# A change to a kernel

A Trainium2 kernel in Tile. Each change is traced through the code before it is run; then its result is given, and at the end why.

## The inputs

From the reference program:

~~~python
D_MODEL = 2048
BATCH = 1
SEQ = 256
DEPTH = 2
POOL_WINDOWS = (2, 4, 8, 16)
N_POOL_GROUPS = len(POOL_WINDOWS)
POOL_GROUP_DIM = D_MODEL // N_POOL_GROUPS
HEAD_DIM = 128
N_HEADS = D_MODEL // HEAD_DIM
DILATED_BRANCHES = ((128, 1), (512, 4), (2048, 16))
ATTN_BLOCK = 128
D_FF = 128 * ((8 * D_MODEL // 3 + 127) // 128)
CONV_WIDTH = 3
N_A_LAYERS = DEPTH // 2
N_B_LAYERS = DEPTH - N_A_LAYERS
DEEPNORM_ALPHA = (2.0 * DEPTH) ** 0.25
DEEPNORM_BETA = (8.0 * DEPTH) ** -0.25
LN_EPS = 1e-5
NEG_INF = -1e30
kernel_name = "yoco_pool_dilated_attn_convffn_deepnorm"
_drawn_inputs = setup_inputs
def setup_inputs(seed: int = 0) -> dict:
    key = jax.random.key(seed)
    ks = jax.random.split(key, 20)
    f32 = jnp.float32
    D, G, C, F = D_MODEL, N_POOL_GROUPS, POOL_GROUP_DIM, D_FF
    def nrm(k, shape, scale):
        return jax.random.normal(k, shape, f32) * scale
    return {
        "x": nrm(ks[0], (BATCH, SEQ, D), 1.0),
        "pool_w_in": nrm(ks[1], (N_A_LAYERS, D, D), D ** -0.5),
        "pool_w_grp": nrm(ks[2], (N_A_LAYERS, G, C, C), C ** -0.5),
        "pool_scale": 1.0 + nrm(ks[3], (N_A_LAYERS, D), 0.1),
        "pool_w_out": nrm(ks[4], (N_A_LAYERS, D, D), D ** -0.5 * DEEPNORM_BETA),
        "attn_w_q": nrm(ks[5], (N_B_LAYERS, D, D), D ** -0.5),
        "attn_w_o": nrm(ks[6], (N_B_LAYERS, D, D), D ** -0.5 * DEEPNORM_BETA),
        "shared_w_k": nrm(ks[7], (D, D), D ** -0.5),
        "shared_w_v": nrm(ks[8], (D, D), D ** -0.5 * DEEPNORM_BETA),
        "ffn_w_up": nrm(ks[9], (DEPTH, D, 2 * F), D ** -0.5 * DEEPNORM_BETA),
        "ffn_conv_w": nrm(ks[10], (DEPTH, CONV_WIDTH, 2 * F), CONV_WIDTH ** -0.5),
        "ffn_conv_b": nrm(ks[11], (DEPTH, 2 * F), 0.02),
        "ffn_w_down": nrm(ks[12], (DEPTH, F, D), F ** -0.5 * DEEPNORM_BETA),
        "ln1_g": 1.0 + nrm(ks[13], (DEPTH, D), 0.02),
        "ln1_b": nrm(ks[14], (DEPTH, D), 0.02),
        "ln2_g": 1.0 + nrm(ks[15], (DEPTH, D), 0.02),
        "ln2_b": nrm(ks[16], (DEPTH, D), 0.02),
    }
def setup_inputs(seed=0):
    import zlib
    import numpy as np
    out = dict(_drawn_inputs(seed))
    spreads = {}
    factors = {'ffn_conv_b': 8.0}
    for name, (base, spread) in spreads.items():
        noise = np.random.default_rng([zlib.crc32(name.encode()), seed]).standard_normal(out[name].shape)
        drawn = base * np.exp(spread * noise) if base else spread * noise
        out[name] = __import__('jax').numpy.asarray(drawn.astype(out[name].dtype))
    for name, factor in factors.items():
        out[name] = (out[name] * factor).astype(out[name].dtype)
    return out
~~~

## The kernel

This version passes the check below.

~~~python
import math
from contextlib import ExitStack
import concourse.bass as bass
import concourse.tile as tile
from concourse import mybir
from concourse._compat import with_exitstack
from concourse.masks import make_identity
F32 = mybir.dt.float32
F32R = mybir.dt.float32r
I32 = mybir.dt.int32
AF = mybir.ActivationFunctionType
OP = mybir.AluOpType
AX = mybir.AxisListType
D = 2048
T = 256
P = 128
NQ = 4
FF = 5504
NF = FF // P
ALPHA = 4.0 ** 0.25
EPS = 1e-5
SP_AHEAD = 3
LD_AHEAD = 5
NEG = -1e30
@with_exitstack
def trunk(ctx: ExitStack, tc: tile.TileContext, x, pool_w_in, pool_w_grp, pool_scale, pool_w_out,
          attn_w_q, attn_w_o, shared_w_k, shared_w_v, ffn_w_up, ffn_conv_w, ffn_conv_b, ffn_w_down,
          ln1_g, ln1_b, ln2_g, ln2_b, out):
    nc = tc.nc
    V, A, PE = nc.vector, nc.scalar, nc.tensor
    ctx.enter_context(tc.manual_schedule())
    const = ctx.enter_context(tc.tile_pool(name="const", bufs=1))
    rawp = ctx.enter_context(tc.tile_pool(name="rawp", bufs=2))
    wp = ctx.enter_context(tc.tile_pool(name="wp", bufs=SP_AHEAD + 1))
    xcp = ctx.enter_context(tc.tile_pool(name="xcp", bufs=7))
    hp = ctx.enter_context(tc.tile_pool(name="hp", bufs=5))
    lnp = ctx.enter_context(tc.tile_pool(name="lnp", bufs=1))
    psp = ctx.enter_context(tc.tile_pool(name="psp", bufs=8, space=bass.MemoryType.PSUM))
    def bank(nm):
        return psp.tile([P, 512], F32, name=nm, tag="ps")
    units = []
    state = {"loaded": 0, "split": 0, "done": 0}
    raw, wh, wl = {}, {}, {}
    pending = []
    def pieces(i, nk):
        return [slice(k, k + 1) for k in range(nk)] if i < 3 else [slice(0, nk)]
    def do_load(i):
        src = units[i][0]
        nk, n = src.shape[0] // P, src.shape[1]
        raw[i] = rawp.tile([P, nk, n], F32, name=f"raw{i}", tag="raw")
        rows = src.rearrange("(k p) n -> p k n", p=P)
        for s in pieces(i, nk):
            nc.sync.dma_start(raw[i][:, s], rows[:, s])
    def do_split(i):
        r = raw.pop(i)
        shape = [P, r.shape[1], r.shape[2]]
        wh[i] = wp.tile(shape, F32R, name=f"wh{i}", tag="wh")
        wl[i] = wp.tile(shape, F32R, name=f"wl{i}", tag="wl")
        for s in pieces(i, r.shape[1]):
            A.copy(wh[i][:, s], r[:, s])
            V.tensor_tensor(wl[i][:, s], r[:, s], wh[i][:, s].bitcast(F32), OP.subtract)
    def ahead(i):
        while state["loaded"] < min(len(units), i + LD_AHEAD + 1):
            do_load(state["loaded"])
            state["loaded"] += 1
        n = min(i, SP_AHEAD)
        while state["split"] < min(len(units), i + n + 1):
            do_split(state["split"])
            state["split"] += 1
    def later(n, fn):
        if n == 0:
            fn()
        else:
            pending.append([n, fn])
    def run_units(upto):
        while state["done"] < upto:
            i = state["done"]
            ahead(i)
            _, mm, post = units[i]
            mm(wh.pop(i), wl.pop(i))
            ready = [p for p in pending if p[0] <= 1]
            rest = [p for p in pending if p[0] > 1]
            for p in rest:
                p[0] -= 1
            pending[:] = rest
            for p in ready:
                p[1]()
            if post is not None:
                post()
            state["done"] += 1
    XW = T + 2
    def mm_quad(xq, ps, first, last, mode, mid):
        def go(h, l):
            nk, nb = h.shape[1], h.shape[2] // P
            order = [(k, m) for k in range(nk) for m in range(nb)]
            if last:
                order = [(k, m) for m in range(nb) for k in range(nk)]
            if first:
                for m in range(nb):
                    ps.append(bank("acc"))
            q = xq()
            n = XW if mode == "x" else T
            for i, (k, m) in enumerate(order):
                c = slice(m * P, (m + 1) * P)
                st, sp = first and k == 0, last and k == nk - 1
                if mode == "ab":
                    PE.matmul(ps[m], h[:, k, c], q[:, k, :, :T], start=st, stop=False)
                    PE.matmul(ps[m][:, :T], l[:, k, c], q[:, k, 0, :T], start=False, stop=sp)
                else:
                    PE.matmul(ps[m][:, :n], h[:, k, c], q[:, k, 0, :n], start=st, stop=False)
                    PE.matmul(ps[m][:, :n], h[:, k, c], q[:, k, 1, :n], start=False, stop=False)
                    PE.matmul(ps[m][:, :n], l[:, k, c], q[:, k, 0, :n], start=False, stop=sp)
                if mid is not None and i == 7:
                    mid()
        return go
    def group(w, r0s, c0, ncol, xqs, post, mode="ab", mids=()):
        ps = []
        for j, (r0, nr) in enumerate(r0s):
            last = j == len(r0s) - 1
            units.append((w[r0:r0 + nr, c0:c0 + ncol],
                          mm_quad(xqs[j], ps, j == 0, last, mode, mids[j] if j < len(mids) else None),
                          (lambda: post(ps)) if last else None))
    def group_tm(w, r0s, c0, ncol, xqs, post, apart=False):
        ps, held = [], []
        def go_t(h, l, q, t, j):
            nk = h.shape[1]
            s = slice(t * P, t * P + P)
            for k in range(nk):
                xh, xl = q[:, k, 0, s], q[:, k, 1, s]
                PE.matmul(ps[t], xh, h[:, k, :], start=j == 0 and k == 0, stop=False)
                PE.matmul(ps[t], xh, l[:, k, :], start=False, stop=False)
                PE.matmul(ps[t], xl, h[:, k, :], start=False, stop=j == len(r0s) - 1 and k == nk - 1)
        def mk(j):
            def go(h, l):
                if j == 0:
                    ps.extend([bank("t0"), bank("t1")])
                held.append((h, l, xqs[j]()))
                if not apart:
                    for t in range(2):
                        go_t(*held[j], t, j)
                    return
                go_t(*held[j], 0, j)
                if j == len(r0s) - 1:
                    post(0, ps[0])
                    for i in range(j + 1):
                        go_t(*held[i], 1, i)
            return go
        def done():
            for t in range(1 if apart else 0, 2):
                post(t, ps[t])
        for j, (r0, nr) in enumerate(r0s):
            units.append((w[r0:r0 + nr, c0:c0 + ncol], mk(j), done if j == len(r0s) - 1 else None))
    def quad_tile(nm):
        return xcp.tile([P, 4, 2, XW], F32R, name=nm, tag="xc")
    def lo_part(dst, src, n):
        V.tensor_tensor(dst[:, 0:n, 1, :T], src, dst[:, 0:n, 0, :T].bitcast(F32), OP.subtract)
    def split_act(dst, src):
        n = src.shape[1]
        A.copy(dst[:, 0:n, 0, :T], src)
        lo_part(dst, src, n)
    rows4 = [(512 * j, 512) for j in range(4)]
    pools = {}
    H, XC, XP, ST = {}, {}, {}, {}
    vec, cvec = [], []
    ident = const.tile([P, P], F32, name="ident")
    ones = const.tile([P, P], F32, name="ones")
    ones4 = const.tile([P, P], F32, name="ones4")
    epst = const.tile([P, 1], F32, name="epst")
    inv = const.tile([P, 1, 16], F32, name="inv")
    cnt = const.tile([P, 3, P], F32, name="cnt")
    negm = const.tile([P, 3, P], F32, name="negm")
    xsrcs = [lambda j=j: XC[j] for j in range(4)]
    psrcs = [lambda j=j: XP[j] for j in range(4)]
    def resid_add(c, first):
        def post(ps):
            for m in range(4):
                y = H[c][:, m, :]
                if first:
                    V.scalar_tensor_tensor(y, y, ALPHA, ps[m][:, :T], op0=OP.mult, op1=OP.add)
                else:
                    V.tensor_tensor(y, y, ps[m][:, :T], OP.add)
            for m in range(4):
                y = H[c][:, m, :]
                V.tensor_tensor(y, y, ps[m][:, T:], OP.add)
        return post
    def resid_last(c, first, lay, which, after):
        def post(ps):
            for m in range(4):
                y = H[c][:, m, :]
                if first and c == 0:
                    V.scalar_tensor_tensor(y, y, ALPHA, ps[m][:, :T], op0=OP.mult, op1=OP.add)
                else:
                    V.tensor_tensor(y, y, ps[m][:, :T], OP.add)
                if c == 3 and m % 2 == 1:
                    square(3, m - 1)
            if c == 0:
                later(1, lambda: shift(first, lay, which))
            elif c < 3:
                later(1, lambda: stats(c))
                later(2, lambda: xp(c, lay, which))
            else:
                folds(3)
                xp(3, lay, which)
                later(1, lambda: chain(ps[0], lay, which, after))
        return post
    def square(q, m):
        if m == 0:
            ST["sq"] = lnp.tile([P, 4, T], F32, name="sq", tag="sq")
        A.activation(ST["sq"][:, m:m + 2], H[q][:, m:m + 2], AF.Square)
    def fold(src, acc, nm):
        t2 = lnp.tile([P, 2, T], F32, name="fold2", tag="fold2")
        V.tensor_tensor(t2, src[:, 0:2, :], src[:, 2:4, :], OP.add)
        t1 = lnp.tile([P, T], F32, name=nm, tag="f1" if acc is not None else nm)
        V.tensor_tensor(t1, t2[:, 0, :], t2[:, 1, :], OP.add)
        if acc is None:
            return t1
        V.tensor_tensor(acc, acc, t1, OP.add)
        return acc
    def folds(q):
        ST["S"] = fold(H[q], ST["S"], "S")
        ST["Q"] = fold(ST["sq"], ST["Q"], "Q")
    def stats(q):
        square(q, 0)
        square(q, 2)
        folds(q)
    def shift(first, lay, which):
        s = fold(H[0], None, "S")
        ps = bank("shift")
        PE.matmul(ps[:, :T], ones4, s, start=True, stop=True)
        cs = lnp.tile([P, 1, T], F32, name="cs", tag="cs")
        A.copy(cs[:, 0, :], ps[:, :T])
        cb = cs.to_broadcast([P, 4, T])
        ST["S"] = ST["Q"] = None
        def pre(q):
            if first:
                V.scalar_tensor_tensor(H[q], H[q], ALPHA, cb, op0=OP.mult, op1=OP.subtract)
            else:
                V.tensor_tensor(H[q], H[q], cb, OP.subtract)
        def one():
            V.tensor_tensor(H[0], H[0], cb, OP.subtract)
            pre(1)
            stats(0)
        def two():
            xp(0, lay, which)
            pre(2)
            pre(3)
        later(1, one)
        later(2, two)
    def xp(q, lay, which):
        g0 = 32 * which
        XP[q] = t = quad_tile("xp")
        for m in range(4):
            g = vec[lay][:, g0 + 4 * q + m:g0 + 4 * q + m + 1]
            A.activation(t[:, m, 0, :T], H[q][:, m, :], AF.Copy, scale=g)
            V.scalar_tensor_tensor(t[:, m, 1, :T], H[q][:, m, :], g, t[:, m, 0, :T].bitcast(F32),
                                   op0=OP.mult, op1=OP.subtract)
        gb = vec[lay][:, g0:g0 + 32].rearrange("p (s k) -> p k s", s=2)[:, 4 * q:4 * q + 4]
        V.tensor_copy(t[:, :, 0, T:], gb)
        V.tensor_tensor(t[:, :, 1, T:], gb, t[:, :, 0, T:].bitcast(F32), OP.subtract)
    def chain(ps, lay, which, after):
        PE.matmul(ps[:, :T], ones, ST["S"], start=True, stop=True)
        PE.matmul(ps[:, T:], ones, ST["Q"], start=True, stop=True)
        msq = lnp.tile([P, T], F32, name="m2", tag="f1")
        A.activation(msq, ps[:, :T], AF.Square)
        mc = lnp.tile([P, 1, T], F32, name="mc", tag="S")
        A.copy(mc[:, 0, :], ps[:, :T])
        var = lnp.tile([P, T], F32, name="var", tag="Q")
        V.tensor_tensor(var, ps[:, T:], msq, OP.subtract)
        A.activation(var, var, AF.Sqrt, bias=epst)
        rs = lnp.tile([P, 1, T], F32, name="rs", tag="cs")
        mr = lnp.tile([P, T], F32, name="mr", tag="mr")
        ST["rs"], ST["mr"] = rs, mr
        mb, rb = mc.to_broadcast([P, 4, T]), rs.to_broadcast([P, 4, T])
        g0 = 32 * which
        def norm(q):
            V.tensor_tensor(H[q], H[q], mb, OP.subtract)
            V.tensor_tensor(H[q], H[q], rb, OP.mult)
        def affine(q):
            XC[q] = quad_tile("xc")
            for m in range(4):
                j = 4 * q + m
                A.activation(H[q][:, m, :], H[q][:, m, :], AF.Identity,
                             scale=vec[lay][:, g0 + j:g0 + j + 1], bias=vec[lay][:, g0 + 16 + j:g0 + 17 + j])
            A.copy(XC[q][:, :, 0, :T], H[q])
        def lo(q):
            lo_part(XC[q], H[q], 4)
            if after is not None:
                later(4, lambda: after(q))
        def one():
            V.reciprocal(rs[:, 0, :], var)
            V.tensor_tensor(mr, mc[:, 0, :], rs[:, 0, :], OP.mult)
            norm(0)
        later(1, one)
        for q in range(4):
            later(2 + q, lambda q=q: affine(q))
            if q < 3:
                later(2 + q, lambda q=q: norm(q + 1))
            later(3 + q, lambda q=q: lo(q))
    def norm_evac(ps, nb, tmp, dst):
        wgb = lnp.tile([P, 4, 2], F32, name="wgb", tag="wgb", bufs=2)
        for m in range(nb):
            A.copy(wgb[:, m, :], ps[m][:, T:XW])
        ts = []
        for m in range(nb):
            t = tmp()
            V.tensor_tensor(t, ps[m][:, :T], ST["rs"][:, 0, :], OP.mult)
            ts.append(t)
        for m in range(nb):
            V.scalar_tensor_tensor(ts[m], ST["mr"], wgb[:, m, 0:1], ts[m], op0=OP.mult, op1=OP.subtract)
            A.activation(dst(m), ts[m], AF.Identity, scale=-1.0, bias=wgb[:, m, 1:2])
    def turns(mark, n):
        a, b = units[mark:mark + n], units[mark + n:mark + 2 * n]
        units[mark:mark + 2 * n] = a[:n - 1] + b[:n - 1] + a[n - 1:] + b[n - 1:]
    def add_resid(w, rows, srcs, first):
        for c in range(4):
            group(w, rows, 512 * c, 512, srcs, resid_add(c, first))
    def add_last(w, rows, srcs, first, lay, which, after=None):
        for c in range(4):
            group(w, rows, 512 * c, 512, srcs, resid_last(c, first, lay, which, after), mode="a")
    PADW = 16
    pooled_q, mixed_q = {}, {}
    def pool_post(g):
        def post(ps):
            pp = pools["pool"]
            w = 2 << g
            p = pools["pb"][g % 2]
            for m in range(4):
                A.copy(p[:, m, PADW:], ps[m][:, :T])
            cur, lo, sh = p, 0, 1
            while sh < w:
                nxt = pp.tile([P, 4, PADW + T], F32, name="sw", tag="sw", bufs=2)
                V.tensor_tensor(nxt[:, :, lo + sh:], cur[:, :, lo + sh:], cur[:, :, lo:PADW + T - sh], OP.add)
                cur, lo, sh = nxt, lo + sh, 2 * sh
            po = pp.tile([P, 4, T], F32, name="po", tag="po")
            n = w - 1
            e = pp.tile([P, 4, 16], F32, name="edge", tag="edge", bufs=2)
            V.tensor_tensor(e[:, :, :n], cur[:, :, PADW:PADW + n], inv[:, :, :n].to_broadcast([P, 4, n]), OP.mult)
            V.tensor_tensor(po[:, :, :n], e[:, :, :n], p[:, :, PADW:PADW + n], OP.subtract)
            V.scalar_tensor_tensor(po[:, :, n:], cur[:, :, PADW + n:], 1.0 / w, p[:, :, PADW + n:],
                                   op0=OP.mult, op1=OP.subtract)
            pooled_q[g] = quad_tile("pooled")
            split_act(pooled_q[g], po)
        return post
    def grp_post(g):
        def post(ps):
            mixed_q[g] = t = quad_tile("mixed")
            for m in range(4):
                sc = vec[0][:, 64 + 4 * g + m:65 + 4 * g + m]
                A.activation(t[:, m, 0, :T], ps[m][:, :T], AF.Copy, scale=sc)
                V.scalar_tensor_tensor(t[:, m, 1, :T], ps[m][:, :T], sc, t[:, m, 0, :T].bitcast(F32),
                                       op0=OP.mult, op1=OP.subtract)
        return post
    XIN = {}
    def x_quad(q):
        xin = XIN
        H[q] = hp.tile([P, 4, T], F32, name="h", tag="h")
        XC[q] = quad_tile("xc")
        for half in range(2):
            ps = bank("xT")
            for kk in range(2):
                for t in range(2):
                    k = 2 * half + kk
                    PE.transpose(ps[:, kk * T + t * P:kk * T + t * P + P], xin[q, t][:, k * P:(k + 1) * P], ident)
            pv2 = ps.rearrange("p (k t) -> p k t", k=2)
            s = slice(2 * half, 2 * half + 2)
            A.copy(XC[q][:, s, 0, :T], pv2)
            V.tensor_tensor(XC[q][:, s, 1, :T], pv2, XC[q][:, s, 0, :T].bitcast(F32), OP.subtract)
            A.copy(H[q][:, s, :], pv2)
    def add_in(g, mids=()):
        group(pool_w_in[0], rows4, 512 * g, 512, xsrcs, pool_post(g), mode="a", mids=mids)
    def add_grp(g):
        group(pool_w_grp[0, g], [(0, 512)], 0, 512, [lambda: pooled_q[g]], grp_post(g), mode="a")
    marks = []
    add_in(3, mids=[lambda q=q: x_quad(q) for q in (1, 2, 3)])
    add_in(2)
    add_grp(3)
    add_in(1)
    add_grp(2)
    add_in(0)
    add_grp(1)
    mark = len(units)
    add_last(pool_w_out[0], [(512 * j, 512) for j in (3, 2, 1, 0)], [lambda j=j: mixed_q[j] for j in (3, 2, 1, 0)],
             True, 0, 0)
    outs = units[mark:]
    del units[mark:]
    units.extend(outs[:2])
    add_grp(0)
    units.extend(outs[2:])
    marks.append(len(units))
    def ffn(lay):
        w_up, w_dn = ffn_w_up[lay], ffn_w_down[lay]
        gq, gates = {}, {}
        def pads():
            u = pools["ffn"].tile([P, 4, 2 + T], F32, name="u", tag="t4")
            V.memset(u[:, :, 0:2], 0.0)
            return u
        def evac(ps, nb, xmode):
            fp = pools["ffn"]
            u = pads()
            def tmp():
                return fp.tile([P, T], F32, name="ut", tag="t1", bufs=4)
            if xmode:
                norm_evac(ps, nb, tmp, lambda m: u[:, m, 2:])
                return u
            for m in range(nb):
                t = tmp()
                A.copy(t, ps[m][:, T:])
                V.tensor_tensor(u[:, m, 2:], ps[m][:, :T], t, OP.add)
            return u
        def conv(u, blk0, nb):
            cv = cvec[lay]
            c = pools["ffn"].tile([P, 4, T], F32, name="c", tag="t4")
            for m in range(nb):
                j = blk0 + m
                A.activation(c[:, m, :], u[:, m, 2:], AF.Identity, scale=cv[:, 2, j:j + 1], bias=cv[:, 3, j:j + 1])
            for i in (1, 0):
                for m in range(nb):
                    j = blk0 + m
                    V.scalar_tensor_tensor(c[:, m, :], u[:, m, i:i + T], cv[:, i, j:j + 1], c[:, m, :],
                                           op0=OP.mult, op1=OP.add)
            return c
        def gate_post(q, nb, xmode):
            def post(ps):
                u = evac(ps, nb, xmode)
                def two():
                    c = conv(u, 4 * q, nb)
                    def three():
                        s = u[:, :nb, 2:]
                        A.activation(s, c[:, :nb], AF.Sigmoid)
                        V.tensor_tensor(c[:, :nb], s, c[:, :nb], OP.mult)
                        gates[q] = c
                    later(1, three)
                later(1, two)
            return post
        def val_post(q, nb, xmode):
            def post(ps):
                u = evac(ps, nb, xmode)
                c = conv(u, NF + 4 * q, nb)
                def two():
                    s = gates.pop(q)
                    V.tensor_tensor(s[:, :nb], s[:, :nb], c[:, :nb], OP.mult)
                    gq[q] = quad_tile("g")
                    split_act(gq[q], s[:, :nb])
                later(1, two)
            return post
        def up(q):
            nb = min(4, NF - 4 * q)
            x0 = q == 0
            group(w_up, rows4, 512 * q, nb * P, psrcs if x0 else xsrcs, gate_post(q, nb, x0),
                  mode="x" if x0 else "ab")
            group(w_up, rows4, FF + 512 * q, nb * P, psrcs if x0 else xsrcs, val_post(q, nb, x0),
                  mode="x" if x0 else "ab")
        def down(qs, last=False):
            rows = [(512 * q, min(512, FF - 512 * q)) for q in qs]
            srcs = [lambda q=q: gq[q] for q in qs]
            mark = len(units)
            if lay == 1:
                for c in range(4):
                    group_tm(w_dn, rows, 512 * c, 512, srcs, tm_post(c, last), apart=last and c == 3)
            elif last:
                add_last(w_dn, rows, srcs, False, 0, 1)
            else:
                add_resid(w_dn, rows, srcs, qs[0] == 0)
            turns(mark, len(rows))
        for a, b in ((0, 3), (3, 6), (6, 8), (8, 11)):
            for q in range(a, b):
                up(q)
            down(range(a, b), b == 11)
    HT = {}
    def to_tokens(q):
        v = hp.tile([P, 4, T], F32, name="ht", tag="h").rearrange("p a t -> p (a t)").rearrange("p (t c) -> p t c", t=2)
        for t in range(2):
            ps = bank("hT")
            for m in range(4):
                PE.transpose(ps[:, m * P:(m + 1) * P], H[q][:, m, t * P:(t + 1) * P], ident)
            A.activation(v[:, t, :], ps, AF.Copy, scale=ALPHA)
        HT[q] = v
    def tm_post(c, last):
        def post(t, ps):
            y = HT[c][:, t, :]
            V.tensor_tensor(y, y, ps, OP.add)
            if not last:
                return
            if c == 0 and t == 0:
                ST["bn"] = lnp.tile([P, 2, 4, 6], F32, name="bn", tag="bn")
            V.bn_stats(ST["bn"][:, t, c, :], y)
            if c == 2 and t == 1:
                for nm, w in (("g", ln2_g), ("b", ln2_b)):
                    r = rawp.tile([P, 4, 512], F32, name=nm, tag="raw")
                    nc.sync.dma_start(r.rearrange("p a c -> p (a c)"), w[1:2, :].to_broadcast([P, D]))
                    ST[nm] = r
            if c == 3:
                mv = lnp.tile([P, 4], F32, name="mv", tag="mv", bufs=2)
                V.bn_aggr(mv[:, 0:2], ST["bn"][:, t])
                A.activation(mv[:, 2:3], mv[:, 1:2], AF.Sqrt, bias=epst)
                V.reciprocal(mv[:, 3:4], mv[:, 2:3])
                for cc in range(4):
                    z = HT[cc][:, t, :]
                    V.scalar_tensor_tensor(z, z, mv[:, 0:1], ST["g"][:, cc, :], op0=OP.subtract, op1=OP.mult)
                    V.scalar_tensor_tensor(z, z, mv[:, 3:4], ST["b"][:, cc, :], op0=OP.mult, op1=OP.add)
                    nc.sync.dma_start(out[0, t * P:(t + 1) * P, 512 * cc:512 * cc + 512], z)
        return post
    ffn(0)
    marks.append(len(units))
    scale = 1.0 / math.sqrt(P)
    qk, pr, oq, pT, vts = {}, {}, {}, {}, {}
    def v_post(c):
        def post(t, ps):
            if t == 0:
                vts[c] = pools["attn"].tile([P, 2, 512], F32, name="vt", tag="vt", bufs=2)
                A.copy(vts[c][:, 0, :], ps)
            else:
                V.tensor_copy(vts[c][:, 1, :], ps)
                later(1, lambda: transposes(c))
                later(2, lambda: outputs(c))
        return post
    def qk_post(nm, hq):
        def post(ps):
            ap = pools["attn"]
            o = ap.tile([P, 4, T], F32, name=nm, tag=nm)
            qk[nm] = o
            def tmp():
                return ap.tile([P, T], F32, name="qt", tag="t1", bufs=4)
            if hq == 0:
                norm_evac(ps, 4, tmp, lambda m: o[:, m, :])
            else:
                for m in range(4):
                    t = tmp()
                    A.copy(t, ps[m][:, T:])
                    V.tensor_tensor(o[:, m, :], ps[m][:, :T], t, OP.add)
            if nm == "q":
                later(1, lambda: scores(hq, range(0, 2)))
                later(2, lambda: scores(hq, range(2, 4)))
        return post
    def scores(hq, ms):
        ap = pools["attn"]
        for m in ms:
            ps = bank("s")
            q, k = qk["q"][:, m, :], qk["k"][:, m, :]
            PE.matmul(ps[:, 0:P], q[:, :P], k[:, :P], start=True, stop=True)
            PE.matmul(ps[:, P:3 * P], q[:, P:], k, start=True, stop=True)
            s = ap.tile([P, 3, P], F32, name="p", tag="p", bufs=4)
            sf, nf, cf = (t.rearrange("p a b -> p (a b)") for t in (s, negm, cnt))
            V.scalar_tensor_tensor(sf, ps[:, :3 * P], scale, nf, op0=OP.mult, op1=OP.add)
            mx = ap.tile([P, 6], F32, name="mx", tag="mx", bufs=4)
            parts = ((0, slice(0, P)), (1, slice(P, 3 * P)))
            for t, sl in parts:
                V.tensor_reduce(mx[:, t:t + 1], sf[:, sl], AX.X, OP.max)
            V.tensor_scalar(mx[:, 2:4], mx[:, 0:2], -1.0, None, op0=OP.mult)
            for t, sl in parts:
                A.activation(sf[:, sl], sf[:, sl], AF.Exp, bias=mx[:, 2 + t:3 + t])
            pr[hq, m] = (s, mx)
        for m in ms:
            s, mx = pr[hq, m]
            sf, cf = (t.rearrange("p a b -> p (a b)") for t in (s, cnt))
            for t, sl in parts:
                V.scalar_tensor_tensor(sf[:, sl], sf[:, sl], 1.0, cf[:, sl], op0=OP.mult, op1=OP.mult,
                                       accum_out=mx[:, 4 + t:5 + t])
            V.reciprocal(mx[:, 0:2], mx[:, 4:6])
            for t, sl in parts:
                V.tensor_scalar(sf[:, sl], sf[:, sl], mx[:, t:t + 1], None, op0=OP.mult)
    def transposes(hq):
        for m in range(4):
            ps = bank("pT")
            s, _ = pr.pop((hq, m))
            for i in range(3):
                PE.transpose(ps[:, i * P:(i + 1) * P], s[:, i, :], ident)
            t = pools["attn"].tile([P, 3 * P], F32, name="pTs", tag="pT", bufs=4)
            A.copy(t, ps[:, :3 * P])
            pT[hq, m] = t
    def outputs(hq):
        oq[hq] = quad_tile("o")
        vt = vts.pop(hq)
        for m in range(4):
            hd = slice(m * P, (m + 1) * P)
            ps = bank("o")
            t = pT.pop((hq, m))
            PE.matmul(ps[:, :T], vt[:, 0, hd], t[:, :T], start=True, stop=False)
            PE.matmul(ps[:, P:T], vt[:, 1, hd], t[:, T:], start=False, stop=True)
            A.copy(oq[hq][:, m, 0, :T], ps[:, :T])
            V.tensor_tensor(oq[hq][:, m, 1, :T], ps[:, :T], oq[hq][:, m, 0, :T].bitcast(F32), OP.subtract)
    for hq in range(4):
        x0 = hq == 0
        group(shared_w_k, rows4, 512 * hq, 512, psrcs if x0 else xsrcs, qk_post("k", hq), mode="x" if x0 else "ab")
        group(attn_w_q[0], rows4, 512 * hq, 512, psrcs if x0 else xsrcs, qk_post("q", hq), mode="x" if x0 else "ab")
        group_tm(shared_w_v, rows4, 512 * hq, 512, xsrcs, v_post(hq))
    add_last(attn_w_o[0], rows4, [lambda j=j: oq[j] for j in range(4)], True, 1, 0, after=to_tokens)
    marks.append(len(units))
    ffn(1)
    marks.append(len(units))
    with tc.tile_pool(name="start", bufs=1) as stp:
        for q in range(NQ):
            for t in range(2):
                XIN[q, t] = stp.tile([P, 512], F32, name=f"xin{q}{t}")
                nc.sync.dma_start(XIN[q, t], x[0, t * P:(t + 1) * P, 512 * q:512 * q + 512])
            if q < 2:
                do_load(q)
                state["loaded"] = q + 1
        make_identity(nc, ident)
        V.memset(ones, 1.0 / D)
        V.memset(ones4, 4.0 / D)
        V.memset(epst, EPS)
        for c in range(16):
            nc.gpsimd.memset(inv[:, :, c:c + 1], 1.0 / (c + 1))
        vrow, crow = [], []
        for l in range(2):
            n = 80 if l == 0 else 64
            r = stp.tile([80, P], F32, name=f"vrow{l}")
            for j, w in enumerate((ln1_g, ln1_b, ln2_g, ln2_b)):
                nc.gpsimd.dma_start(r[16 * j:16 * j + 16], w[l].rearrange("(k p) -> k p", p=P))
            if l == 0:
                nc.gpsimd.dma_start(r[64:80], pool_scale[0].rearrange("(k p) -> k p", p=P))
            vrow.append((r, n))
            cr = stp.tile([2 * NF, 4, P], F32, name=f"crow{l}")
            nc.gpsimd.dma_start(cr[:, 0:3, :], ffn_conv_w[l].rearrange("j (k p) -> k j p", p=P))
            nc.gpsimd.dma_start(cr[:, 3, :], ffn_conv_b[l].rearrange("(k p) -> k p", p=P))
            crow.append(cr)
        x_quad(0)
        def late_consts():
            for l in range(2):
                r, n = vrow[l]
                ps = bank("vT")
                PE.transpose(ps[:, :n], r[:n], ident[:n, :n])
                t = const.tile([P, 80], F32, name=f"vec{l}")
                A.copy(t[:, :n], ps[:, :n])
                vec.append(t)
                ps = bank("cT")
                for j in range(4):
                    PE.transpose(ps[:, 128 * j:128 * j + 2 * NF], crow[l][:, j, :], ident[:2 * NF, :2 * NF])
                t = const.tile([P, 4, 2 * NF], F32, name=f"cv{l}")
                A.copy(t, ps.rearrange("p (j c) -> p j c", j=4)[:, :, :2 * NF])
                cvec.append(t)
        run_units(3)
        late_consts()
    with tc.tile_pool(name="pool", bufs=1) as pp:
        pools["pool"] = pp
        pools["pb"] = [pp.tile([P, 4, PADW + T], F32, name=f"pb{i}") for i in range(2)]
        for b in pools["pb"]:
            V.memset(b[:, :, :PADW], 0.0)
        def masks():
            dist = pp.tile([P, 3, P], F32, name="dist")
            for i in range(3):
                nc.gpsimd.iota(dist[:, i, :], pattern=[[-1, P]], base=P * (i == 1), channel_multiplier=1,
                               allow_small_or_imprecise_dtypes=True)
            idist = pp.tile([P, 3, P], I32, name="idist")
            im = pp.tile([P, 3, P], I32, name="im")
            fm = pp.tile([P, 3, P], F32, name="fm")
            V.tensor_copy(idist, dist)
            V.tensor_scalar(cnt, dist, float(P), None, op0=OP.is_le)
            for dil in (4, 16):
                V.tensor_scalar(im, idist, dil - 1, None, op0=OP.bitwise_and)
                V.tensor_copy(fm, im)
                V.scalar_tensor_tensor(cnt, fm, 0.0, cnt, op0=OP.is_equal, op1=OP.add)
            V.scalar_tensor_tensor(cnt, dist, 0.0, cnt, op0=OP.is_ge, op1=OP.mult)
            V.tensor_scalar(negm, cnt, 0.0, NEG, op0=OP.is_equal, op1=OP.mult)
        later(7, masks)
        run_units(marks[0])
    with tc.tile_pool(name="ffn0", bufs=4) as fp:
        pools["ffn"] = fp
        run_units(marks[1])
    with tc.tile_pool(name="attn", bufs=1) as ap:
        pools["attn"] = ap
        run_units(marks[2])
    with tc.tile_pool(name="ffn1", bufs=4) as fp:
        pools["ffn"] = fp
        run_units(marks[3])
_INS = ["x", "pool_w_in", "pool_w_grp", "pool_scale", "pool_w_out", "attn_w_q", "attn_w_o", "shared_w_k",
        "shared_w_v", "ffn_w_up", "ffn_conv_w", "ffn_conv_b", "ffn_w_down", "ln1_g", "ln1_b", "ln2_g", "ln2_b"]
_OUTS = [((1, 256, 2048), "float32")]
def kernel(**inputs):
    import numpy as _np
    import concourse.bacc as _bacc
    import concourse.tile as _tile
    from concourse import mybir as _mybir
    from concourse.bass_utils import run_bass_kernel_spmd as _run
    nc = _bacc.Bacc("TRN2", target_bir_lowering=False, num_devices=1)
    arrays, args = {}, []
    for name in _INS:
        a = _np.ascontiguousarray(inputs[name])
        arrays[f"in_{name}_dram"] = a
        args.append(nc.dram_tensor(f"in_{name}_dram", a.shape, _mybir.dt.from_np(a.dtype), kind="ExternalInput").ap())
    for i, (shape, dtype) in enumerate(_OUTS):
        dt = _mybir.dt.from_np(_np.dtype(dtype))
        args.append(nc.dram_tensor(f"out_{i}_dram", shape, dt, kind="ExternalOutput").ap())
    with _tile.TileContext(nc) as tc:
        trunk(tc, *args)
    r = _run(nc, [arrays], core_ids=[0])
    got = tuple(r.results[0][f"out_{i}_dram"] for i in range(len(_OUTS)))
    return got[0]
~~~

## The check

Each version is built for the chip and then run in the instruction-level simulator with its race detector on. The run must end, and the outputs must be finite and agree with the reference within bounds. A version can fail by a data race, a semaphore race, a deadlock, NaN or inf, wrong values, a read of memory that it has not written, or a refusal by the build. The simulator fills memory that was never written with NaN and refuses most reads of bytes that still belong to an earlier tile. Tile gives a tile its slot at its first write; tiles of one tag take their slots in the order in which the code first writes them, while other ready work may be reordered; a deadlock over slots is found when the kernel is built.

## Change 1, to the kernel above

~~~diff
--- before.py
+++ after.py
@@ -30,7 +30,7 @@
     V, A, PE = nc.vector, nc.scalar, nc.tensor
     ctx.enter_context(tc.manual_schedule())
     const = ctx.enter_context(tc.tile_pool(name="const", bufs=1))
-    rawp = ctx.enter_context(tc.tile_pool(name="rawp", bufs=2))
+    rawp = ctx.enter_context(tc.tile_pool(name="rawp", bufs=3))
     wp = ctx.enter_context(tc.tile_pool(name="wp", bufs=SP_AHEAD + 1))
     xcp = ctx.enter_context(tc.tile_pool(name="xcp", bufs=7))
     hp = ctx.enter_context(tc.tile_pool(name="hp", bufs=5))
@@ -63,7 +63,7 @@
         while state["loaded"] < min(len(units), i + LD_AHEAD + 1):
             do_load(state["loaded"])
             state["loaded"] += 1
-        n = min(i, SP_AHEAD)
+        n = 0 if i < 3 else SP_AHEAD
         while state["split"] < min(len(units), i + n + 1):
             do_split(state["split"])
             state["split"] += 1
@@ -194,14 +194,16 @@
                 if c == 3 and m % 2 == 1:
                     square(3, m - 1)
             if c == 0:
-                later(1, lambda: shift(first, lay, which))
+                s = fold(H[0], None, "S")
+                later(2, lambda: shift(s, first, lay, which))
             elif c < 3:
-                later(1, lambda: stats(c))
-                later(2, lambda: xp(c, lay, which))
+                n = 3 if c == 1 and not first else 1
+                later(n, lambda: stats(c))
+                later(n + 1, lambda: xp(c, lay, which))
             else:
                 folds(3)
                 xp(3, lay, which)
-                later(1, lambda: chain(ps[0], lay, which, after))
+                later(2, lambda: chain(ps[0], lay, which, after))
         return post
     def square(q, m):
         if m == 0:
@@ -223,8 +225,7 @@
         square(q, 0)
         square(q, 2)
         folds(q)
-    def shift(first, lay, which):
-        s = fold(H[0], None, "S")
+    def shift(s, first, lay, which):
         ps = bank("shift")
         PE.matmul(ps[:, :T], ones4, s, start=True, stop=True)
         cs = lnp.tile([P, 1, T], F32, name="cs", tag="cs")
@@ -300,14 +301,13 @@
         wgb = lnp.tile([P, 4, 2], F32, name="wgb", tag="wgb", bufs=2)
         for m in range(nb):
             A.copy(wgb[:, m, :], ps[m][:, T:XW])
-        ts = []
-        for m in range(nb):
-            t = tmp()
-            V.tensor_tensor(t, ps[m][:, :T], ST["rs"][:, 0, :], OP.mult)
-            ts.append(t)
-        for m in range(nb):
-            V.scalar_tensor_tensor(ts[m], ST["mr"], wgb[:, m, 0:1], ts[m], op0=OP.mult, op1=OP.subtract)
-            A.activation(dst(m), ts[m], AF.Identity, scale=-1.0, bias=wgb[:, m, 1:2])
+        for m0 in range(0, nb, 2):
+            ts = [(m, tmp()) for m in range(m0, min(nb, m0 + 2))]
+            for m, t in ts:
+                V.tensor_tensor(t, ps[m][:, :T], ST["rs"][:, 0, :], OP.mult)
+            for m, t in ts:
+                V.scalar_tensor_tensor(t, ST["mr"], wgb[:, m, 0:1], t, op0=OP.mult, op1=OP.subtract)
+                A.activation(dst(m), t, AF.Identity, scale=-1.0, bias=wgb[:, m, 1:2])
     def turns(mark, n):
         a, b = units[mark:mark + n], units[mark + n:mark + 2 * n]
         units[mark:mark + 2 * n] = a[:n - 1] + b[:n - 1] + a[n - 1:] + b[n - 1:]
@@ -331,7 +331,7 @@
                 nxt = pp.tile([P, 4, PADW + T], F32, name="sw", tag="sw", bufs=2)
                 V.tensor_tensor(nxt[:, :, lo + sh:], cur[:, :, lo + sh:], cur[:, :, lo:PADW + T - sh], OP.add)
                 cur, lo, sh = nxt, lo + sh, 2 * sh
-            po = pp.tile([P, 4, T], F32, name="po", tag="po")
+            po = pp.tile([P, 4, PADW + T], F32, name="po", tag="sw", bufs=2)[:, :, :T]
             n = w - 1
             e = pp.tile([P, 4, 16], F32, name="edge", tag="edge", bufs=2)
             V.tensor_tensor(e[:, :, :n], cur[:, :, PADW:PADW + n], inv[:, :, :n].to_broadcast([P, 4, n]), OP.mult)
@@ -365,7 +365,7 @@
             s = slice(2 * half, 2 * half + 2)
             A.copy(XC[q][:, s, 0, :T], pv2)
             V.tensor_tensor(XC[q][:, s, 1, :T], pv2, XC[q][:, s, 0, :T].bitcast(F32), OP.subtract)
-            A.copy(H[q][:, s, :], pv2)
+            later(1 if q == 0 else 2, lambda s=s, pv2=pv2: A.copy(H[q][:, s, :], pv2))
     def add_in(g, mids=()):
         group(pool_w_in[0], rows4, 512 * g, 512, xsrcs, pool_post(g), mode="a", mids=mids)
     def add_grp(g):
@@ -385,7 +385,7 @@
     del units[mark:]
     units.extend(outs[:2])
     add_grp(0)
-    units.extend(outs[2:])
+    units.extend([outs[2], outs[4], outs[3]] + outs[5:])
     marks.append(len(units))
     def ffn(lay):
         w_up, w_dn = ffn_w_up[lay], ffn_w_down[lay]
@@ -507,12 +507,14 @@
     def v_post(c):
         def post(t, ps):
             if t == 0:
-                vts[c] = pools["attn"].tile([P, 2, 512], F32, name="vt", tag="vt", bufs=2)
+                vts[c] = pools["attn"].tile([P, 2, 512], F32, name="vt", tag="vt")
                 A.copy(vts[c][:, 0, :], ps)
             else:
                 V.tensor_copy(vts[c][:, 1, :], ps)
-                later(1, lambda: transposes(c))
-                later(2, lambda: outputs(c))
+                later(1, lambda: transposes(c, (0, 1)))
+                later(2, lambda: outputs(c, (0, 1)))
+                later(2, lambda: transposes(c, (2, 3)))
+                later(3, lambda: outputs(c, (2, 3)))
         return post
     def qk_post(nm, hq):
         def post(ps):
@@ -520,7 +522,7 @@
             o = ap.tile([P, 4, T], F32, name=nm, tag=nm)
             qk[nm] = o
             def tmp():
-                return ap.tile([P, T], F32, name="qt", tag="t1", bufs=4)
+                return ap.tile([P, T], F32, name="qt", tag="t1", bufs=2)
             if hq == 0:
                 norm_evac(ps, 4, tmp, lambda m: o[:, m, :])
             else:
@@ -529,8 +531,8 @@
                     A.copy(t, ps[m][:, T:])
                     V.tensor_tensor(o[:, m, :], ps[m][:, :T], t, OP.add)
             if nm == "q":
-                later(1, lambda: scores(hq, range(0, 2)))
-                later(2, lambda: scores(hq, range(2, 4)))
+                later(2, lambda: scores(hq, range(0, 2)))
+                later(3, lambda: scores(hq, range(2, 4)))
         return post
     def scores(hq, ms):
         ap = pools["attn"]
@@ -559,19 +561,20 @@
             V.reciprocal(mx[:, 0:2], mx[:, 4:6])
             for t, sl in parts:
                 V.tensor_scalar(sf[:, sl], sf[:, sl], mx[:, t:t + 1], None, op0=OP.mult)
-    def transposes(hq):
-        for m in range(4):
+    def transposes(hq, ms):
+        for m in ms:
             ps = bank("pT")
             s, _ = pr.pop((hq, m))
             for i in range(3):
                 PE.transpose(ps[:, i * P:(i + 1) * P], s[:, i, :], ident)
-            t = pools["attn"].tile([P, 3 * P], F32, name="pTs", tag="pT", bufs=4)
+            t = pools["attn"].tile([P, 3 * P], F32, name="pTs", tag="pT", bufs=2)
             A.copy(t, ps[:, :3 * P])
             pT[hq, m] = t
-    def outputs(hq):
-        oq[hq] = quad_tile("o")
-        vt = vts.pop(hq)
-        for m in range(4):
+    def outputs(hq, ms):
+        if ms[0] == 0:
+            oq[hq] = quad_tile("o")
+        vt = vts[hq]
+        for m in ms:
             hd = slice(m * P, (m + 1) * P)
             ps = bank("o")
             t = pT.pop((hq, m))
@@ -602,20 +605,26 @@
         V.memset(epst, EPS)
         for c in range(16):
             nc.gpsimd.memset(inv[:, :, c:c + 1], 1.0 / (c + 1))
+        x_quad(0)
+        run_units(3)
+    with tc.tile_pool(name="pool", bufs=1) as pp:
+        pools["pool"] = pp
+        pools["pb"] = [pp.tile([P, 4, PADW + T], F32, name=f"pb{i}") for i in range(2)]
+        for b in pools["pb"]:
+            V.memset(b[:, :, :PADW], 0.0)
         vrow, crow = [], []
         for l in range(2):
             n = 80 if l == 0 else 64
-            r = stp.tile([80, P], F32, name=f"vrow{l}")
+            r = pp.tile([80, P], F32, name=f"vrow{l}")
             for j, w in enumerate((ln1_g, ln1_b, ln2_g, ln2_b)):
                 nc.gpsimd.dma_start(r[16 * j:16 * j + 16], w[l].rearrange("(k p) -> k p", p=P))
             if l == 0:
                 nc.gpsimd.dma_start(r[64:80], pool_scale[0].rearrange("(k p) -> k p", p=P))
             vrow.append((r, n))
-            cr = stp.tile([2 * NF, 4, P], F32, name=f"crow{l}")
+            cr = pp.tile([2 * NF, 4, P], F32, name=f"crow{l}")
             nc.gpsimd.dma_start(cr[:, 0:3, :], ffn_conv_w[l].rearrange("j (k p) -> k j p", p=P))
             nc.gpsimd.dma_start(cr[:, 3, :], ffn_conv_b[l].rearrange("(k p) -> k p", p=P))
             crow.append(cr)
-        x_quad(0)
         def late_consts():
             for l in range(2):
                 r, n = vrow[l]
@@ -630,33 +639,28 @@
                 t = const.tile([P, 4, 2 * NF], F32, name=f"cv{l}")
                 A.copy(t, ps.rearrange("p (j c) -> p j c", j=4)[:, :, :2 * NF])
                 cvec.append(t)
-        run_units(3)
-        late_consts()
-    with tc.tile_pool(name="pool", bufs=1) as pp:
-        pools["pool"] = pp
-        pools["pb"] = [pp.tile([P, 4, PADW + T], F32, name=f"pb{i}") for i in range(2)]
-        for b in pools["pb"]:
-            V.memset(b[:, :, :PADW], 0.0)
-        def masks():
-            dist = pp.tile([P, 3, P], F32, name="dist")
-            for i in range(3):
-                nc.gpsimd.iota(dist[:, i, :], pattern=[[-1, P]], base=P * (i == 1), channel_multiplier=1,
-                               allow_small_or_imprecise_dtypes=True)
-            idist = pp.tile([P, 3, P], I32, name="idist")
-            im = pp.tile([P, 3, P], I32, name="im")
-            fm = pp.tile([P, 3, P], F32, name="fm")
+        later(2, late_consts)
+        run_units(marks[0])
+    with tc.tile_pool(name="ffn0", bufs=4) as fp:
+        pools["ffn"] = fp
+        def masks(i):
+            dist = fp.tile([P, P], F32, name="dist", tag="dist", bufs=1)
+            nc.gpsimd.iota(dist, pattern=[[-1, P]], base=P * (i == 1), channel_multiplier=1,
+                           allow_small_or_imprecise_dtypes=True)
+            idist = fp.tile([P, P], I32, name="idist", tag="idist", bufs=1)
+            im = fp.tile([P, P], I32, name="im", tag="im", bufs=1)
+            fm = fp.tile([P, P], F32, name="fm", tag="fm", bufs=1)
+            cn = cnt[:, i, :]
             V.tensor_copy(idist, dist)
-            V.tensor_scalar(cnt, dist, float(P), None, op0=OP.is_le)
+            V.tensor_scalar(cn, dist, float(P), None, op0=OP.is_le)
             for dil in (4, 16):
                 V.tensor_scalar(im, idist, dil - 1, None, op0=OP.bitwise_and)
                 V.tensor_copy(fm, im)
-                V.scalar_tensor_tensor(cnt, fm, 0.0, cnt, op0=OP.is_equal, op1=OP.add)
-            V.scalar_tensor_tensor(cnt, dist, 0.0, cnt, op0=OP.is_ge, op1=OP.mult)
-            V.tensor_scalar(negm, cnt, 0.0, NEG, op0=OP.is_equal, op1=OP.mult)
-        later(7, masks)
-        run_units(marks[0])
-    with tc.tile_pool(name="ffn0", bufs=4) as fp:
-        pools["ffn"] = fp
+                V.scalar_tensor_tensor(cn, fm, 0.0, cn, op0=OP.is_equal, op1=OP.add)
+            V.scalar_tensor_tensor(cn, dist, 0.0, cn, op0=OP.is_ge, op1=OP.mult)
+            V.tensor_scalar(negm[:, i, :], cn, 0.0, NEG, op0=OP.is_equal, op1=OP.mult)
+        for i in range(3):
+            later(30 + 2 * i, lambda i=i: masks(i))
         run_units(marks[1])
     with tc.tile_pool(name="attn", bufs=1) as ap:
         pools["attn"] = ap
~~~

### Trace

1. The hunks in order.
- `rawp` goes from 2 to 3 slots.
- The split depth becomes 0 for units 0 to 2, then 3.
- `resid_last`: the fold moves into the post, `shift` waits 2 units, c=1 uses n=3 when not `first`, and `chain` waits 2.
- `shift` takes `s` as an argument.
- `norm_evac` works on pairs of blocks.
- `po` joins tag "sw".
- In `x_quad` the copy into H is deferred.
- `outs[4]` goes before `outs[3]`.
- `vt` has 1 slot, attention "t1" 2, "pT" 2; scores come one unit later; transposes and outputs are halved.
- `vrow`, `crow` and `late_consts` move to pool "pool", and `masks` to "ffn0", one third at a time.

2. Space, bytes per partition.
- const: 512·3+32+64+1536·2+640+2752 = 8096.
- rawp 3·8192 = 24576; wp 8·8192 = 65536; xcp 7·8256 = 57792; hp 20480.
- lnp: 4096+2048+5·1024+64+192+64 = 11584.
- Base: 188064.
- start: 8·2048 = 16384.
- pool: pb 8704, sw 8704, edge 512, rows 1024+4096 = 23040, giving 211104.
- ffn0: 16512+4096+2048 = 22656, giving 210720.
- attn: q, k, vt 12288, t1 2048, p 6144, pT 3072, mx 128 = 23680, giving 211744.

The Trainium skill gives about 208 KiB usable, 212992 bytes. Every phase is below it. The old attn phase came to 179872+32896 = 212768, more than any phase now.

3. `later(n)` called in a post at unit u runs at u+n. When called inside `mm` (a mid), the same unit's pass already decrements it. `x_quad(0)` registers 1 before unit 0, so its copies run at unit 0. `x_quad(1)`, in unit 0, registers 2 and runs at unit 1; q=2 runs at unit 2, q=3 at unit 3. Does PSUM overflow? Unit 0: 2 banks (q0) + 4 acc + 2 (q1) = 8. In unit 1, q2's two banks need q0's, which are freed by copies emitted after unit 0. Unit 2 likewise takes q1's. ScalarE's order is XC0, split 0, XC1, H0, split 1, so in that queue the banks that the transposes of unit 1 take wait only on copies ahead of split 1. No cycle forms. `s` and `pv2` are bound as defaults, and H is first read by `pre` or the residual post, far later.

4. Splits. At unit 3 the limit is 3+3+1 = 7, so units 3 to 6 are split; the four wh slots hold unit 3 plus those released by the matmuls of units 0, 1 and 2, already emitted. Raw loads 0 to 5 are issued before split 0 on the sync queue alone, where waiting for a slot blocks only later loads. At the end, "g" and "b" enter the raw tag after every unit has been loaded and split. Closed.

5. Is `vec` ready for its first reader? `later(2, late_consts)` is registered before unit 3 and so runs at unit 4. The first reader is `grp_post(3)`, at unit 8. The `crow` and `vrow` loads are issued in the pool block before any read, and every row that the transposes take ([:n], 2·NF rows) is written. The banks at unit 4 are add_in(2)'s four plus one at a time. Closed.

6. `po` in "sw". For w=16 four sums alternate over two slots; then `cur` holds one, and `po` takes the slot of the previous sum, already read by the last add. For w=2, `po` simply takes the second. `po[:n]` and `po[n:]` together cover T. The next group's first sum takes `cur`'s slot, whose readers come earlier in the code. No two tiles need a third slot.

7. Reordered outs, counted from `outs[0]` = 0: grp0 = 2, outs2 = 3, outs4 = 4, outs3 = 5, outs5 to outs7 = 6 to 8. Banks: c0's 4 plus grp0's 4, then c1's 4 after `grp_post(0)` evacuates. outs3 reads `mixed_q[0]`, made at 2. The fold is at 5, `shift` at 7, `one` at 8, `two` at 9. c1's post is at 8. The danger is `pre(1)`, which scales H[1] by ALPHA: run after c1's add, it would scale the sum as well. Ready functions run before `post()`, so `pre(1)` at 8 precedes it. c2's post is at 12, after `pre(2)` at 9. `stats(1)` at 9 follows `one`. This margin is zero units but it holds.

8. The same for attn_w_o: c0 post 3, shift 5, one 6, two 7 and c1 post 7. `pre(1)` at 6 is in time.

9. ffn(0)'s last down, n=3 after `turns`: a2 = 4, b2 = 5, c2 = 8, d2 = 11. Shift runs at 6, `one` at 7. `shift` clears ST["S"], and c1's `stats` must follow `one`, whose `pre(1)` shifts H[1]: n=3 puts it at 8, after 7. `xp(1)` is at 9, `stats(2)` at 9, `xp(2)` at 10. "sq" is used once per unit in turn. The early fold tile with tag "S" is read by the `shift` matmul before `stats(0)` makes its successor; the earlier `mc` under that tag has finished its reads long before.

10. `chain` at L+2, for L the last unit. The bank ps[0] stays held while the next group takes 4 of the others. `one` is at L+3, `norm_evac` in the post at L+4, so rs and mr are written first. XC affines run at L+4 to L+7, `lo` at L+5 to L+8; the first XC read by PE is unit L+9. Slots of "xc": XC[3] at L+7 needs XP[0], last read at unit L+5. `to_tokens` ends at L+12, before lay 1's first down.

11. `norm_evac` pairs: with 2 "t1" slots, each pair's activation is emitted before the next pair's first write. The other path uses one tile at a time. Closed.

12. Attention with V the v post's unit: transposes(0,1) at V+1; outputs(0,1) then transposes(2,3) at V+2, in that list order, so two "pT" slots suffice; outputs(2,3) at V+3. Scores at Q+2 and Q+3 precede transposes at Q+5. For hq=3, attn_w_o reads `oq[3]` in unit V+4, after V+3. `vt` is rewritten 12 units later. `oq[3]` at V+2 needs an XC slot, freed once unit V's matmuls end.

13. Masks run at ffn0 units 30, 32 and 34 as counted; cnt and negm are first read by scores in attn. All three [:, i, :] slices are written, and GpSimd only writes SBUF here.

14. Nothing found fails. The riskiest new access is c1's add to H[1] at the same unit as `pre(1)` in step 7, closed by `for p in ready: p[1]()` standing before `post()`. The forecast is a pass.

Verdict before the run: it passes the check (chance of passing: 90 in 100).

### Result

The version passed the check.

## Why change 1 passed

A near version deadlocked:

~~~text
DeadlockException: Deadlock detected!
Tile qt_9126 (needed by I-9127, InstTensorTensor from kernel.py::307) is waiting for a slot of tag 't1' of pool 'attn' (bufs=2); all of that tag's slots are held by qt_9122, qt_9124.
Tile raw178_9205 (needed by I-9206, InstDMACopy from kernel.py::53) is waiting for a slot of tag 'raw' of pool 'rawp' (bufs=3); all of that tag's slots are held by raw175_8996, raw176_9054, raw177_9138.
If the tiles on a line above must be live at the same time, raise bufs= for their tag or give some of them another tag.
  line 690, in kernel: with _tile.TileContext(nc) as tc:
~~~

From that version to this one:

~~~diff
--- before.py
+++ after.py
@@ -302,12 +302,11 @@
         for m in range(nb):
             A.copy(wgb[:, m, :], ps[m][:, T:XW])
-        ts = []
-        for m in range(nb):
-            t = tmp()
-            V.tensor_tensor(t, ps[m][:, :T], ST["rs"][:, 0, :], OP.mult)
-            ts.append(t)
-        for m in range(nb):
-            V.scalar_tensor_tensor(ts[m], ST["mr"], wgb[:, m, 0:1], ts[m], op0=OP.mult, op1=OP.subtract)
-            A.activation(dst(m), ts[m], AF.Identity, scale=-1.0, bias=wgb[:, m, 1:2])
+        for m0 in range(0, nb, 2):
+            ts = [(m, tmp()) for m in range(m0, min(nb, m0 + 2))]
+            for m, t in ts:
+                V.tensor_tensor(t, ps[m][:, :T], ST["rs"][:, 0, :], OP.mult)
+            for m, t in ts:
+                V.scalar_tensor_tensor(t, ST["mr"], wgb[:, m, 0:1], t, op0=OP.mult, op1=OP.subtract)
+                A.activation(dst(m), t, AF.Identity, scale=-1.0, bias=wgb[:, m, 1:2])
     def turns(mark, n):
         a, b = units[mark:mark + n], units[mark + n:mark + 2 * n]
~~~

The tightest new place is tag "t1" in pool "attn", cut to `bufs=2`, because `norm_evac` for hq 0 needs a tile for each of `nb` = 4 blocks. The line that holds it is `for m0 in range(0, nb, 2):`. A pair is allocated, multiplied, then finished by its `V.scalar_tensor_tensor` and `A.activation` before the next pair's first write. At most two tiles are live, so each write finds a slot that earlier code has released.

The near version kept two loops over all four blocks. Its third `V.tensor_tensor` (likely I-9127) writes qt_9126, while qt_9122 and qt_9124 hold both slots. The last readers of those two are the `A.activation` calls of the second loop, on Scalar. Each needs the result of its `V.scalar_tensor_tensor`, which stands behind that instruction in Vector's order, which `tc.manual_schedule()` fixes as written. The write waits for readers that cannot start. The message's other line, raw178_9205, is likely a consequence: the raw slots are freed by splits, whose subtracts run on Vector.

The rule comes from the message: tiles live together need that many slots of their tag. The old `bufs=4` had protected the two-loop form. Both ffn pools still have `bufs=4` for "t1".

On a chip. No chip run of this version is shown, and a pass in the simulator leaves that open.

The trace in hindsight. The forecast was right. Step 11 decided it: each pair's activation precedes the next pair's first write, and the other path of `qk_post` holds one tile at a time. It closes the risk without naming the Vector order that would have hung.

Step 12 has one false phrase: "freed once unit V's matmuls end". `oq[3]` is the eighth tile beside four XC and three oq tiles, and XC[0] is last read by the V group's j = 0 unit, V-3. The slot is free earlier, so the conclusion stands.

The space totals (188064, 211104, 210720, 211744, 212768) and the unit schedules recount correctly, but step 13's 30, 32 and 34 hold only when counted from one: a `later(n)` registered before a block's first unit runs n - 1 units after it, so in the zero-based count of step 7 they are 29, 31 and 33, which changes nothing. The pass settles the doubts about space and about `pre(1)` before c1's post. No step rested on left-out lines.

To carry over. When a tag's `bufs` is cut under `tc.manual_schedule()`, count for every loop that allocates from it how many tiles are written before the first one's last reader, or an instruction which that reader waits for, is issued on the same in-order engine; here four against two slots hung until the loop went by pairs.
